# A change to a kernel

A Trainium2 kernel in raw Bass. Each change is traced through the code before it is run; then its result is given, and at the end why.

## The inputs

From the reference program:

~~~python
D_MODEL = 1024
BATCH = 1
SEQ = 2048
DEPTH = 1
GRID_W = 64
CTX_LEN = 256
DN_HEADS = 4
DN_HEAD_DIM = 128
DN_WIDTH = DN_HEADS * DN_HEAD_DIM
DN_CHUNK = 64
DN_CONV_W = 3
HY_WIDTH = 256
HY_BANDS = 16
HY_EMB = 1 + 2 * HY_BANDS
HY_ORDER = 64
HY_CONV_W = 3
HY_TARGET = 1e-2
HY_FAST = 0.3
HY_SLOW = 1.5
SC_WIDTH = 256
SC_CONV_W = 3
N_BRANCH = 3
A_COLS = 4 * DN_WIDTH + 4 * DN_HEADS
B_OFF = A_COLS
C_OFF = B_OFF + 3 * HY_WIDTH
G_OFF = C_OFF + 3 * SC_WIDTH
N_IN = G_OFF + N_BRANCH * D_MODEL
N_EXPERTS = 16
CAPACITY_FACTOR = 2
EXPERT_FF = 768
NORM_EPS = 1e-6
kernel_name = "hybrid_deltanet_hyena_shortconv_ecmoe_diffusion"
~~~

The reference program's inputs, by name, type and shape:

~~~text
x: float32 [1, 2048, 1024]
c: float32 [1, 1024]
ctx: float32 [1, 256, 1024]
c_ctx: float32 [1024]
ada_w: float32 [1, 1024, 6144]
ada_b: float32 [1, 6144]
norm1_g: float32 [1, 1024]
norm2_g: float32 [1, 1024]
w_in: float32 [1, 1024, 6672]
dn_conv_w: float32 [1, 3, 1536]
dn_a_log: float32 [1, 2, 4]
dn_dt_bias: float32 [1, 2, 4]
dn_norm_g: float32 [1, 128]
hy_conv_w: float32 [1, 3, 768]
hy_conv_b: float32 [1, 768]
hy_w1: float32 [1, 33, 64]
hy_b1: float32 [1, 64]
hy_w2: float32 [1, 64, 64]
hy_b2: float32 [1, 64]
hy_w3: float32 [1, 64, 512]
hy_freq: float32 [1, 64]
hy_d_bias: float32 [1, 256]
sc_conv_w: float32 [1, 3, 256]
w_branch_a: float32 [1, 512, 1024]
w_branch_b: float32 [1, 256, 1024]
w_branch_c: float32 [1, 256, 1024]
w_out: float32 [1, 1024, 1024]
router_w: float32 [1, 1024, 16]
exp_w_gate: float32 [1, 16, 1024, 768]
exp_w_up: float32 [1, 16, 1024, 768]
exp_w_down: float32 [1, 16, 768, 1024]
final_norm_g: float32 [1024]
~~~

## The kernel

This version passes the check below. Parts that the changes do not touch are left out, as marked.

~~~python
import math
from contextlib import ExitStack
import numpy as np
import concourse.bass as bass
from concourse import mybir
F32 = mybir.dt.float32
U32 = mybir.dt.uint32
ALU = mybir.AluOpType
ACT = mybir.ActivationFunctionType
AXX = mybir.AxisListType.X
ds = bass.ds
P = 128
D = 1024
KD = D // P
SEQ, CTX = 2048, 256
TOK = CTX + SEQ
TW = 512
NT = SEQ // TW
GRID_W = 64
HEADS, HD = 4, 128
# ... lines 21 to 32 left out
NE, CAP, FF = 16, 256, 768
# ... lines 34 to 38 left out
R_HYW, R_HYB, R_SCW, R_HYD, R_DNW, R_MLP = 41, 59, 65, 71, 73, 109
# ... lines 40 to 95 left out
def build(nc, A, out, stop=99):
    scr = lambda name, shape: nc.dram_tensor(name, shape, F32).ap()
# ... lines 98 to 105 left out
    mod_d = scr("mod_d", (1, 4 * D))
    x1_d, h2_d = scr("x1_d", (SEQ, D)), scr("h2_d", (SEQ, D + NE))
    with ExitStack() as top:
        used = []
        def sem(name):
            used.append(nc.alloc_semaphore(name))
            return used[-1]
        def recycle():
            nc.clear_and_free_semaphores(list(used))
            nc.all_engine_barrier()
            used.clear()
        def sbt(stack, name, shape, dt=F32):
            return stack.enter_context(nc.sbuf_tensor(name, shape, dt))
        PS = [top.enter_context(nc.psum_tensor(f"bank{i}", [P, 512], F32)) for i in range(8)]
# ... lines 120 to 124 left out
        epst = sbt(top, "epst", [P, 1])
# ... lines 126 to 136 left out
        with ExitStack() as st:
# ... lines 138 to 161 left out
            with nc.Block() as block:
# ... lines 163 to 203 left out
                def _(act):
# ... lines 205 to 237 left out
                    def scaled(g):
                        tiles = groups[g][0]
                        act.wait_ge(rstd_ok, g + 1)
                        for j in range(tiles // 2, tiles):
                            last = act.activation(rows_of(g)[:, j, :], rows_of(g)[:, j, :], ACT.Copy, scale=ss[:, g, j:j + 1])
                        last.then_inc(xn_act, 1)
                    def to_hT(g):
# ... lines 245 to 247 left out
                        for k in range(1, KD, 2):
                            act.wait_ge(xT_mm, g * KD + k + 1)
                            act.activation(h_of(k, off, tiles * P), PS[k % 4][:, 0:tiles * P], ACT.Identity,
                                           bias=sh1[:, k, s:s + 1], scale=gain1[:, k, s:s + 1]).then_inc(ev_act, 1)
# ... lines 252 to 277 left out
                def _(dve):
# ... lines 279 to 328 left out
                    bias = cols[:, R_ADAB:R_ADAB + 16].unsqueeze(2).to_broadcast([P, 16, 2])
# ... lines 330 to 335 left out
                    def scaled(g):
                        tiles = groups[g][0]
                        dve.wait_ge(rstd_ok, g + 1)
                        for j in range(tiles // 2):
                            last = dve.tensor_scalar(rows_of(g)[:, j, :], rows_of(g)[:, j, :], ss[:, g, j:j + 1], None, ALU.mult)
                        last.then_inc(xn_dve, 1)
# ... lines 342 to 439 left out
        with ExitStack() as st:
# ... lines 441 to 447 left out
            NMOD, AB = 8, 3
            ada2, acc, n2g, modb = sbt(st, "ada2", [P, 2, KD, 512]), sbt(st, "acc", [P, AB, 512]), sbt(st, "n2g", [P, D]), sbt(st, "modb", [P, 4, D])
# ... lines 450 to 470 left out
            with nc.Block() as block:
                @block.sync
                def _(sp):
# ... lines 474 to 476 left out
                    def store(g):
# ... lines 478 to 484 left out
                        if kind != 2:
                            dst = (qT_d, kT_d, None, sz_d)[kind]
# ... lines 487 to 489 left out
                        if kind in (1, 2):
                            r = turn_no[g]
                            dst = (None, kN_d, vN_d)[kind]
# ... lines 493 to 522 left out
                def _(pe):
# ... lines 524 to 543 left out
                    def turn(g):
                        r, n = turn_no[g], units[g][2]
                        if units[g][1] == 1:
                            pe.wait_ge(yn_ok, norm_no[g] + 1)
                        else:
                            pe.wait_ge(y_ok, g + 1)
                        if r >= 2:
                            pe.wait_ge(nat_ok, r - 1)
                        for j in range(width(n) // P):
                            last = pe.transpose(PS[6 + r % 2][:, j * P:(j + 1) * P], yb[:, g % YB, j * P:(j + 1) * P], eye[:, :])
                        last.then_inc(tr_mm, 1)
# ... lines 555 to 631 left out
                def _(dve):
# ... lines 633 to 655 left out
                    def normed(g):
                        q, w = norm_no[g], width(units[g][2])
                        scale = HD ** -0.5 if units[g][1] == 0 else 1.0
# ... lines 659 to 672 left out
                    def mod_out(b):
# ... lines 674 to 676 left out
                        dst = modb[:, b // 2, b % 2 * 512:(b % 2 + 1) * 512]
# ... lines 678 to 781 left out
        with ExitStack() as st:
# ... lines 783 to 788 left out
            S, R, V, O = big("S", 2), big("R", 2), big("V", 2), big("O", 4)
# ... lines 790 to 1109 left out
        with ExitStack() as st:
# ... lines 1111 to 1119 left out
            with nc.Block() as block:
# ... lines 1121 to 1128 left out
                def _(pe):
                    def turn(h, n):
                        pe.wait_ge(z_ok, h * NT + n + 1)
                        pe.wait_ge(znat_ok, h * NT + n + 1)
                        for j in range(4):
                            last = pe.transpose(PS[4 + n % 2][:, j * P:(j + 1) * P], tmp[:, n % 2, j * P:(j + 1) * P], eye[:, :])
                        last.then_inc(z_tr, 1)
# ... lines 1136 to 1150 left out
                def _(act):
# ... lines 1152 to 1154 left out
                    with act.Fori(0, 2) as h:
                        for u, (kind, n) in enumerate(kinds):
                            sl = slice(n * TW, (n + 1) * TW)
                            if kind == 5:
# ... lines 1159 to 1161 left out
                                act.activation(tm2[:, :], tmp[:, n % 2, :], ACT.Copy,
                                               scale=cols[:, ds(h + (R_SCW + 2), 1)]).then_inc(c1, 1)
# ... lines 1164 to 1167 left out
                            if kind < 3:
# ... lines 1169 to 1172 left out
                                dst = (x0T[:, ds(h, 1), sl].rearrange("p a t -> p (a t)"), x1s[:, sl], tmp[:, n % 2, :])[kind]
                                act.activation(dst, src, ACT.Identity, bias=cols[:, ds(h + (R_HYB + kind * 2), 1)],
                                               scale=cols[:, ds(h + (R_HYW + 6 + kind * 2), 1)]).then_inc(c1, 1)
# ... lines 1176 to 1199 left out
                def _(dve):
# ... lines 1201 to 1203 left out
                    with dve.Fori(0, 2) as h:
                        for u, (kind, n) in enumerate(kinds):
# ... lines 1206 to 1222 left out
                            else:
                                dst = (x0T[:, ds(h, 1), sl].rearrange("p a t -> p (a t)"), x1s[:, sl], tmp[:, n % 2, :])[kind]
# ... lines 1225 to 1308 left out
        with ExitStack() as st:
# ... lines 1310 to 1316 left out
            with nc.Block() as block:
# ... lines 1318 to 1360 left out
                def _(act):
# ... lines 1362 to 1377 left out
                    dst = fb_d.rearrange("r n k c -> (r n) (k c)")
# ... lines 1379 to 1458 left out
        TILES = SEQ // P
# ... lines 1460 to 1548 left out
        with ExitStack() as st:
            raw, S1, S2, S4 = sbt(st, "raw_w", [P, 2, KD, 2 * P]), *[sbt(st, n, [P, 4, P]) for n in ("S1", "S2", "S4")]
            T1, T2, T4 = [sbt(st, n, [P, 4, TW]) for n in ("T1", "T2", "T4")]
            bw = sbt(st, "bw", [P, KD, 2 * P])
            p1s, p5s, u2s = [sbt(st, n, [P, TW]) for n in ("p1s", "p5s", "u2s")]
            sg, mg = sbt(st, "sg_m", [P, 4, TW]), sbt(st, "mg", [P, 4, TW])
            raw_in, bw_in, mg_st = [sem("raw_in0"), sem("raw_in1")], [sem(f"bw_in{j}") for j in range(3)], [sem(f"mg_st{i}") for i in range(4)]
            p1_mm, p5_mm, c11_mm, u2_mm, c12_mm, u3_mm, c21_mm, o_mm = [sem(n) for n in ("p1_mm", "p5_mm", "c11_mm", "u2_mm", "c12_mm", "u3_mm", "c21_mm", "o_mm")]
            s1_ok, s2_ok, s3_ok, s4_ok = [sem(n) for n in ("s1_ok", "s2_ok", "s3_ok", "s4_ok")]
            t1_ok, t2_ok, t3_ok, t4_ok = [sem(n) for n in ("t1_ok", "t2_ok", "t3_ok", "t4_ok")]
            p1s_ok, p5s_ok, u2s_ok, c11_ok, c12_ok, c22_ok = [sem(n) for n in ("p1s_ok", "p5s_ok", "u2s_ok", "c11_ok", "c12_ok", "c22_ok")]
# ... lines 1560 to 1562 left out
            QP = NQ // 2
# ... lines 1564 to 1569 left out
            X, Y, Z = [lambda q, b=b: PS[b + 3 * (q % 2)] for b in range(3)]
            O = lambda q, i: PS[6 + i % 2]
            sums = lambda q: sum(1 for v in quads[:q] if v[2] > 0)
            with nc.Block() as block:
# ... lines 1574 to 1602 left out
                def _(pe):
                    def product(bank, lhs, rhs, first):
                        for k in range(4):
                            mm = pe.matmul(bank[:, :], lhs[:, k, :], rhs[:, k, :], start=first and k == 0, stop=k == 3, skip_group_check=not first)
                        return mm
                    def branch_product(q, i):
# ... lines 1609 to 1615 left out
                        for k in range(nk):
                            mm = pe.matmul(O(q, i)[:, :], bw[:, k0 + k, r * P:(r + 1) * P], src[:, k, (2 * p + c) * TW:(2 * p + c + 1) * TW],
                                           start=(k == 0), stop=(k == nk - 1))
                        mm.then_inc(o_mm, 1)
                    for q in range(NQ):
# ... lines 1621 to 1635 left out
                        pe.wait_ge(s2_ok, q + 1)
                        pe.wait_ge(t2_ok, p + 1)
                        pe.wait_ge(p1s_ok, q + 1)
                        product(X(q), S2, T2, False).then_inc(u2_mm, 1)
                        if q >= 1:
                            branch_product(q - 1, 1)
                        pe.wait_ge(s4_ok, q + 1)
                        pe.wait_ge(p5s_ok, q + 1)
                        product(Z(q), S4, t(p, 1, 1), False).then_inc(c12_mm, 1)
                        if q >= 1:
                            branch_product(q - 1, 2)
                        pe.wait_ge(s3_ok, q + 1)
                        pe.wait_ge(t3_ok, p + 1)
                        pe.wait_ge(u2s_ok, q + 1)
                        product(X(q), w(q, 1, 0), t(p, 0, 1), False).then_inc(u3_mm, 1)
                        if q >= 1:
                            branch_product(q - 1, 3)
                        pe.wait_ge(t4_ok, p + 1)
                        pe.wait_ge(c22_ok, q + 1)
                        product(X(q), w(q, 1, 1), T4, False).then_inc(c21_mm, 1)
# ... lines 1656 to 1658 left out
                def _(act):
                    def kept(dst, bank, mm, ok, q):
                        act.wait_ge(mm, q + 1)
                        act.activation(dst[:, :], bank[:, :], ACT.Copy).then_inc(ok, 1)
                    def gate(q, i, src, ok):
                        act.wait_ge(ok, q + 1)
                        act.activation(sg[:, i, :], src, ACT.Sigmoid).then_inc(sg_ok[i], 1)
                    for q in range(NQ):
                        if q >= 1:
                            act.wait_ge(c11_ok, q)
                        kept(p1s, X(q), p1_mm, p1s_ok, q)
                        if q >= 1:
                            act.wait_ge(c22_ok, q)
                        kept(p5s, Z(q), p5_mm, p5s_ok, q)
                        gate(q, 0, sg[:, 0, :], c11_ok)
                        if q >= 1:
                            act.wait_ge(c12_ok, q)
# ... lines 1676 to 1683 left out
                def _(dve):
                    def gated(q, i):
                        dve.wait_ge(o_mm, 4 * q + i + 1)
                        dve.wait_ge(sg_ok[i], q + 1)
                        if quads[q][2] == 0:
                            if q >= 3:
                                dve.wait_ge(mg_st[i], 16 * (q // 3))
                            dst = mg[:, i, :]
                        else:
                            dst = sg[:, i, :]
                        dve.tensor_tensor(dst, sg[:, i, :], O(q, i)[:, :], ALU.mult).then_inc(pr_ok[i], 1)
                    def summed(q, i, bank, mm, other, other_ok, ok):
                        dve.wait_ge(mm, q + 1)
                        dve.wait_ge(other_ok, q + 1)
                        if q >= 1:
                            dve.wait_ge(pr_ok[i], q)
                        if sums(q):
                            dve.wait_ge(add_ok[i], sums(q))
                        dve.tensor_tensor(sg[:, i, :], bank[:, :], other[:, :], ALU.add).then_inc(ok, 1)
                    def s1(q):
                        dve.wait_ge(raw_in[q % 2], 16 * (q // 2 + 1))
                        if q >= 1:
                            dve.wait_ge(p5_mm, q)
                        dve.tensor_tensor(S1[:, :, :], w(q, 1, 0), w(q, 1, 1), ALU.add).then_inc(s1_ok, 1)
                    def s2(q):
                        dve.wait_ge(s1_ok, q + 1)
                        if q >= 1:
                            dve.wait_ge(u2_mm, q)
                        dve.tensor_tensor(S2[:, :, :], S1[:, :, :], w(q, 0, 0), ALU.subtract).then_inc(s2_ok, 1)
                    def s3(q):
                        dve.wait_ge(s1_ok, q + 1)
                        dve.tensor_tensor(w(q, 1, 0), w(q, 0, 0), w(q, 1, 0), ALU.subtract).then_inc(s3_ok, 1)
                    def s4(q):
                        dve.wait_ge(s2_ok, q + 1)
                        if q >= 1:
                            dve.wait_ge(c12_mm, q)
                        dve.tensor_tensor(S4[:, :, :], w(q, 0, 1), S2[:, :, :], ALU.subtract).then_inc(s4_ok, 1)
                    def t1(p):
                        dve.wait_ge(p5_mm, QP * p)
                        dve.tensor_tensor(T1[:, :, :], t(p, 0, 1), t(p, 0, 0), ALU.subtract).then_inc(t1_ok, 1)
                    def t2(p):
                        dve.wait_ge(t1_ok, p + 1)
                        dve.wait_ge(u2_mm, QP * p)
                        dve.tensor_tensor(T2[:, :, :], t(p, 1, 1), T1[:, :, :], ALU.subtract).then_inc(t2_ok, 1)
                    def t3(p):
                        dve.wait_ge(t1_ok, p + 1)
                        dve.tensor_tensor(t(p, 0, 1), t(p, 1, 1), t(p, 0, 1), ALU.subtract).then_inc(t3_ok, 1)
                    def t4(p):
                        dve.wait_ge(t2_ok, p + 1)
                        dve.wait_ge(c21_mm, QP * p)
                        dve.tensor_tensor(T4[:, :, :], t(p, 1, 0), T2[:, :, :], ALU.subtract).then_inc(t4_ok, 1)
                    s1(0)
# ... lines 1736 to 1740 left out
                    for q in range(NQ + 1):
                        turn = q == QP - 1
                        if q >= 1:
                            gated(q - 1, 0)
                        if q % QP == 0 and q < NQ:
                            t4(q // QP)
                        if q < NQ:
                            summed(q, 0, Y(q), c11_mm, p1s, p1s_ok, c11_ok)
                        if q + 1 < NQ:
                            s1(q + 1)
# ... lines 1751 to 1753 left out
                        if turn:
                            t1(1)
                        if q >= 1:
                            gated(q - 1, 1)
                        if q < NQ:
                            summed(q, 1, Z(q), c12_mm, u2s, u2s_ok, c12_ok)
                        if q + 1 < NQ:
                            s2(q + 1)
                        if turn:
                            t2(1)
                        if q >= 1:
                            gated(q - 1, 2)
                        if q + 1 < NQ:
                            s4(q + 1)
                        if q < NQ:
                            summed(q, 2, X(q), u3_mm, p5s, p5s_ok, c22_ok)
                        if turn:
                            t3(1)
                        if q >= 1:
                            gated(q - 1, 3)
                @block.gpsimd
                def _(pool):
                    for q in range(NQ):
                        if quads[q][2] == 0:
                            continue
                        for i in range(4):
                            pool.wait_ge(pr_ok[i], q + 1)
                            pool.tensor_tensor(mg[:, i, :], mg[:, i, :], sg[:, i, :], ALU.add).then_inc(add_ok[i], 1)
        if stop == 12:
            return
        yst.close()
        PH.close()
        fst = top.enter_context(ExitStack())
        aff = sbt(fst, "aff", [P, TILES, NE])
        rt = sbt(fst, "rt", [P, N_RT])
        rt_in, mb_in = sem("rt_in"), sem("mb_in")
# ... lines 1790 to 1806 stand in the diff
                    def load_mt(m):
                        sp.dma_start(mt[:, m % 2], mg_d[:, :, m * 2 * P:(m + 1) * 2 * P].rearrange("k p t -> p k t")).then_inc(mt_in[m % 2], 16)
# ... lines 1809 to 1845 stand in the diff
                            pe.wait_ge(h2_cp, t)
                        for k in range(KD):
                            last = pe.transpose(PS[4 + k // 4][:, k % 4 * P:(k % 4 + 1) * P], h2[:, t % HB, k * P:(k + 1) * P], eye[:, :])
                        last.then_inc(h2_tr, 1)
                    def route(t):
                        pe.wait_ge(h2_cp, t + 1)
                        if t == 0:
                            pe.wait_ge(rw_in, 32)
                        if t >= 1:
                            pe.wait_ge(ex_ok, t)
# ... lines 1856 to 1889 stand in the diff
                            dve.wait_ge(h2_st[t % HB], 16 * (t // HB))
# ... lines 1891 to 1921 stand in the diff
                            act.wait_ge(lg_mm, t - 1)
# ... lines 1923 to 1954 stand in the diff
            affS, votes = sbt(st, "affS", [P, 2, P]), sbt(st, "votes", [P, 1])
            cand, up, full = sbt(st, "cand", [P, 3, 1], U32), sbt(st, "up", [P, 1], U32), sbt(st, "full", [P, 1], U32)
            thrB, cnt = sbt(st, "thrB", [P, P]), sbt(st, "cnt", [P, 4])
            need, zsum = sbt(st, "need", [P, NE]), sbt(st, "zsum", [P, 16])
            slotu, digu, digf = sbt(st, "slotu", [P, TILES, NE], U32), sbt(st, "digu", [P, 2, TILES, NE], U32), sbt(st, "digf", [P, 2, TILES, NE])
            affS_tr, affS_ok, c0_ok, voted, vote_mm, full_ok, pair_ok, cand_ok = sem("affS_tr"), sem("affS_ok"), sem("c0_ok"), sem("voted"), sem("vote_mm"), sem("full_ok"), sem("pair_ok"), sem("cand_ok")
            thrB_ok, thr_tr, cnt_ok, cntB_ok, mask_ok, pos_mm, d_ch = sem("thrB_ok"), sem("thr_tr"), sem("cnt_ok"), sem("cntB_ok"), sem("mask_ok"), sem("pos_mm"), sem("d_ch")
            hot_ok, list_mm, z_ch, spread_ok, idx_mm, slots_ok, aff_st = sem("hot_ok"), sem("list_mm"), sem("z_ch"), sem("spread_ok"), sem("idx_mm"), sem("slots_ok"), sem("aff_st")
            wgu = sbt(st, "wgu", [P, 2, 2, KD, FF])
            wd = sbt(st, "wd", [P, FT, D])
            xe, xeT = sbt(st, "xe", [P, 2, 2, D + NE]), sbt(st, "xeT", [P, 2, KD, CAP])
            hid, sgm, gm1 = sbt(st, "hid_e", [P, FT, CAP]), sbt(st, "sgm", [P, 2, CAP]), sbt(st, "gm1", [P, 2, CAP])
            ye = sbt(st, "ye", [P, 2, D])
# ... lines 1968 to 1973 left out
            mask = hid[:, 0:2, :].rearrange("p g (t e) -> p g t e", e=NE)
            least, slot, chosen = [hid[:, r, :].rearrange("p (t e) -> p t e", e=NE) for r in (2, 3, 4)]
# ... lines 1976 to 1978 left out
            with nc.Block() as block:
                @block.sync
                def _(sp):
                    sp.dma_start(h2_d[:, D:D + NE].rearrange("(t p) e -> p t e", p=P), aff[:, :, :]).then_inc(aff_st, 16)
                    with sp.Fori(0, NE // 2) as i:
# ... lines 1984 to 1991 left out
                def _(dve):
# ... lines 1993 to 2001 left out
                    def threshold():
# ... lines 2003 to 2006 left out
                        for i in range(BITS):
# ... lines 2008 to 2011 left out
                            dve.tensor_scalar(hits[:, 0:2, :], affS[:, :, :], c.bitcast(F32), 0.0, ALU.is_ge, ALU.add, accum_out=votes[:, :]).then_inc(voted, 1)
# ... lines 2013 to 2020 left out
                    def slots():
                        thr = cand[:, BITS % 3, :].bitcast(F32)
                        dve.tensor_copy(thrB[:, :], thr.to_broadcast([P, P])).then_inc(thrB_ok, 1)
                        for g, op in enumerate((ALU.is_gt, ALU.is_equal)):
                            for h in range(2):
                                dve.tensor_scalar(hits[:, 2 * g + h, :], affS[:, h, :], thr, 0.0, op, ALU.add, accum_out=cnt[:, 2 * g + h:2 * g + h + 1]).then_inc(cnt_ok, 1)
                        dve.wait_ge(cnt_ok, 4)
                        dve.tensor_copy(cntB[:, :, :], cnt[:, :].unsqueeze(2).to_broadcast([P, 4, P])).then_inc(cntB_ok, 1)
                        dve.wait_ge(thr_tr, 1)
                        limit = PS[2][:, 0:NE].unsqueeze(1).to_broadcast([P, TILES, NE])
                        for g, op in enumerate((ALU.is_gt, ALU.is_equal)):
                            dve.tensor_tensor(mask[:, g], aff[:, :, :], limit, op).then_inc(mask_ok, 1)
# ... lines 2033 to 2043 left out
                        link(dve.scalar_tensor_tensor(slot[:, :, :], chosen[:, :, :], -2.0 * CAP, slot[:, :, :], ALU.mult, ALU.add))
                        link(dve.tensor_scalar(slotu[:, :, :], slot[:, :, :], 2.0 * CAP, None, ALU.add))
# ... lines 2046 to 2048 left out
                    def one_hot(g):
# ... lines 2050 to 2052 left out
                        index = rt[:, T_IDX:T_IDX + TILES].unsqueeze(2).to_broadcast([P, TILES, 8])
# ... lines 2054 to 2057 left out
                    def listed(g):
# ... lines 2059 to 2065 left out
                        dve.tensor_reduce(zsum[:, :], own[:, :, :].rearrange("p e b -> p b e"), AXX, ALU.add).then_inc(z_ch, 1)
                        dve.wait_ge(z_ch, 2 * g + 2)
                        dve.tensor_tensor(spread[:, :, :], row, zsum[:, :].unsqueeze(1).to_broadcast([P, 8, 16]), ALU.mult).then_inc(spread_ok, 1)
# ... lines 2069 to 2077 left out
                    with dve.Fori(0, NE // 2) as i:
                        for b in range(2):
# ... lines 2080 to 2086 left out
                            for m in range(4):
                                j, c = m // 2, m % 2
                                dve.wait_ge(dn_mm, at * 4 + m + 1)
                                g2 = modb[:, 3, c * 512:(c + 1) * 512]
                                dve.scalar_tensor_tensor(ye[:, j, c * 512:(c + 1) * 512], PS[6 + c][:, :], xe[:, b, j, ds(at + D, 1)], g2,
                                                         ALU.mult, ALU.mult).then_inc(ye_ok, 1)
                @block.scalar
                def _(act):
                    def to_sbuf(at, b):
                        for k2 in range(KD // 2):
                            act.wait_ge(xe_tr, at * 4 + k2 + 1)
                            act.activation(xeT[:, b, 2 * k2:2 * k2 + 2, :].rearrange("p k t -> p (k t)"), PS[k2][:, :], ACT.Copy).then_inc(xe_cp, 1)
                    def expert(i, b, more):
# ... lines 2100 to 2102 left out
                            act.wait_ge(gs_ok, at * FT + f + 1)
                            act.activation(sgm[:, f % 2, :], PS[4 + f % 2][:, 0:CAP], ACT.Sigmoid).then_inc(sg_ok, 1)
                        if more:
                            to_sbuf(at + 1, 1 - b)
                    to_sbuf(0, 0)
                    with act.Fori(0, NE // 2 - 1) as i:
                        for b in range(2):
                            expert(i, b, True)
                    expert(NE // 2 - 1, 0, True)
                    expert(NE // 2 - 1, 1, False)
                @block.tensor
                def _(pe):
                    def threshold():
# ... lines 2116 to 2122 stand in the diff
                    def slots():
                        pe.wait_ge(thrB_ok, 1)
                        pe.transpose(PS[2][:, 0:P], thrB[:, :], eye[:, :]).then_inc(thr_tr, 1)
                        pe.wait_ge(cntB_ok, 1)
                        for g in range(2):
                            for h in range(2):
                                pe.matmul(PS[3 + g][:, 0:17 * NE], cntB[:, 2 * g + h, :], rt[:, (T_E0, T_E1)[h]:(T_E0, T_E1)[h] + 17 * NE], start=(h == 0), stop=False)
                        for g in range(2):
                            pe.wait_ge(mask_ok, g + 1)
                            pe.matmul(PS[3 + g][:, 0:TILES * NE], rt[:, T_SU:T_SU + P], mask[:, g].rearrange("p t e -> p (t e)"), start=False, stop=True).then_inc(pos_mm, 1)
                    def lists(g):
                        pe.wait_ge(hot_ok, 32 * g + 32)
# ... lines 2135 to 2140 left out
                    def turn(i, b, at):
                        pe.wait_ge(xe_in[b], i * 32 + 32)
                        for k2 in range(KD // 2):
                            for k in (2 * k2, 2 * k2 + 1):
                                for j in range(2):
                                    last = pe.transpose(PS[k2][:, (k % 2 * 2 + j) * P:(k % 2 * 2 + j + 1) * P], xe[:, b, j, k * P:(k + 1) * P], eye[:, :])
                            last.then_inc(xe_tr, 1)
                    def expert(i, b, more):
# ... lines 2149 to 2158 left out
                        if more:
                            turn(i + b, 1 - b, at + 1)
# ... lines 2161 to 2177 left out
                    turn(0, 0, 0)
                    lists(1)
                    with pe.Fori(0, NE // 2 - 1) as i:
                        for b in range(2):
                            expert(i, b, True)
                    expert(NE // 2 - 1, 0, True)
                    expert(NE // 2 - 1, 1, False)
                @block.gpsimd
                def _(pool):
# ... lines 2187 to 2196 left out
                    with pool.Fori(0, NE // 2) as i:
                        for b in range(2):
                            at = i * 2 + b
                            gather(ds((at + 1) % NE, 1), 1 - b, at + 2)
                            for j in range(2):
                                pool.wait_ge(ye_ok, at * 4 + j * 2 + 2)
                                plainly(pool)
                                pool.indirect_dma_start(x1_d, bass.IndirectOffsetOnAxis(idc[:, b, j:j + 1], 0), ye[:, j, :], None,
                                                        compute_op=ALU.add).then_inc(ye_st, 16)
                            pool.wait_ge(ye_st, at * 32 + 32)
                            pool.sem_inc(ye_free, 1)
                    pool.wait_ge(xe_in[0], 32 * (NE // 2 + 1))
        if stop == 15:
            return
        with ExitStack() as st:
# ... lines 2212 to 2214 left out
            with nc.Block() as block:
# ... lines 2216 to 2229 left out
                def _(act):
                    act.preload_act_table_set("natural_log_exp_and_others")
                    def square(t):
# ... lines 2233 to 2235 left out
                        act.activation(sqf[:, t % 2, :], x1b[:, t, :], ACT.Square, accum_out=sf[:, t, :]).then_inc(n_sq, 1)
                    square(0)
                    for t in range(TILES):
                        act.wait_ge(n_sq, t + 1)
                        act.activation(sf[:, t, :], sf[:, t, :], ACT.Ln, bias=epst[:, 0:1], scale=1.0 / D).then_inc(n_ln, 1)
# ... lines 2241 to 2243 left out
                        act.activation(sf[:, t, :], sf[:, t, :], ACT.Exp, scale=-0.5).then_inc(n_rt, 1)
# ... lines 2245 to 2259 left out
~~~

## The check

Each version is built for the chip and then run in the instruction-level simulator with its race detector on. The run must end, and the outputs must be finite and agree with the reference within bounds. A version can fail by a data race, a semaphore race, a deadlock, NaN or inf, wrong values, a read of memory that it has not written, or a refusal by the build. The simulator fills memory that was never written with NaN and refuses most reads of bytes that still belong to an earlier tile.

## Change 1, to the kernel above

~~~diff
--- before.py
+++ after.py
@@ -1790,17 +1790,30 @@
         fgb = sbt(fst, "fgb", [P, D])
         modb = sbt(fst, "mods", [P, 4, D])
         with ExitStack() as st:
-            XB, HB = 3, 3
+            XB, HB, NP = 4, 3, TILES // 2
             wo, rw = sbt(st, "wo", [P, KD, D]), sbt(st, "rw", [P, KD, NE])
+            S1, S2, S4 = [sbt(st, n, [P, 4, P]) for n in ("S1_o", "S2_o", "S4_o")]
+            T1, T2, T4 = [sbt(st, n, [P, 4, 512]) for n in ("T1_o", "T2_o", "T4_o")]
+            p1s, p5s, u2s = [sbt(st, n, [P, 512]) for n in ("p1s_o", "p5s_o", "u2s_o")]
             mt = sbt(st, "mt", [P, 2, KD, 2 * P])
             xt, x1 = sbt(st, "xt", [P, 2, D]), sbt(st, "x1", [P, XB, D])
             sqx, h2, h2T = sbt(st, "sqx", [P, D]), sbt(st, "h2", [P, HB, D]), sbt(st, "h2T", [P, 2, KD, P])
             s1 = sbt(st, "s1", [P, XB, 1])
             mx, sm = sbt(st, "mx", [P, 2, 1]), sbt(st, "sm", [P, 2, 1])
             wo_in, rw_in, mt_in, xt_in = [sem("wo_in0"), sem("wo_in1")], sem("rw_in"), [sem("mt_in0"), sem("mt_in1")], [sem("xt_in0"), sem("xt_in1")]
-            wo_mm, g_ok, x1_ok, x1_st, h2_st = sem("wo_mm"), sem("g_ok"), sem("x1_ok"), [sem(f"x1_st{b}") for b in range(XB)], [sem(f"h2_st{b}") for b in range(HB)]
+            x1_st, h2_st = [sem(f"x1_st{b}") for b in range(XB)], [sem(f"h2_st{b}") for b in range(HB)]
+            p1_mm, p5_mm, c11_mm, u2_mm, c12_mm, u3_mm, c21_mm = [sem(n + "_o") for n in ("p1_mm", "p5_mm", "c11_mm", "u2_mm", "c12_mm", "u3_mm", "c21_mm")]
+            s1_ok, s2_ok, s3_ok, s4_ok = [sem(n + "_o") for n in ("s1_ok", "s2_ok", "s3_ok", "s4_ok")]
+            b11_ok, b12_ok, b21_ok, b22_ok, t1_ok, t2_ok, t3_ok, t4_ok = [sem(n + "_o") for n in ("b11_ok", "b12_ok", "b21_ok", "b22_ok", "t1_ok", "t2_ok", "t3_ok", "t4_ok")]
+            p1s_ok, p5s_ok, u2s_ok, c11_ok, c12_ok, c22_ok, c21_ok, xa_ok = [sem(n + "_o") for n in ("p1s_ok", "p5s_ok", "u2s_ok", "c11_ok", "c12_ok", "c22_ok", "c21_ok", "xa_ok")]
             s_sq, s_ln, s_rt, hm_ok, h2_ok, h2_tr, h2_cp = sem("s_sq"), sem("s_ln"), sem("s_rt"), sem("hm_ok"), sem("h2_ok"), sem("h2_tr"), sem("h2_cp")
             lg_mm, mx_ch, ex_ok, rc_ch, aff_ok = sem("lg_mm"), sem("mx_ch"), sem("ex_ok"), sem("rc_ch"), sem("aff_ok")
+            X, Y, Z = lambda m: PS[m % 2], PS[2], PS[3]
+            def a(m, r, c):
+                return mt[:, m % 2, 4 * c:4 * c + 4, r * P:(r + 1) * P]
+            def b(r, c):
+                return wo[:, 4 * r:4 * r + 4, c * 512:(c + 1) * 512]
+            half = lambda v, t, c: v[:, c * 512:(c + 1) * 512]
             with nc.Block() as block:
                 @block.sync
                 def _(sp):
@@ -1809,37 +1822,39 @@
                     def load_xt(t):
                         sp.dma_start(xt[:, t % 2], A["x"][0, t * P:(t + 1) * P, :]).then_inc(xt_in[t % 2], 16)
                     w = A["w_out"][0].rearrange("(k p) c -> p k c", p=P)
+                    sp.dma_start(modb[:, :, :].rearrange("p a b -> p (a b)"), mod_d.to_broadcast([P, 4 * D])).then_inc(mb_in, 16)
                     load_mt(0)
                     for c in range(2):
                         sp.dma_start(wo[:, :, c * 512:(c + 1) * 512], w[:, :, c * 512:(c + 1) * 512]).then_inc(wo_in[c], 16)
+                    load_mt(1)
                     load_xt(0)
-                    sp.dma_start(modb[:, :, :].rearrange("p a b -> p (a b)"), mod_d.to_broadcast([P, 4 * D])).then_inc(mb_in, 16)
                     load_xt(1)
-                    load_mt(1)
                     sp.dma_start(rw[:, :, :], A["router_w"][0].rearrange("(k p) c -> p k c", p=P)).then_inc(rw_in, 16)
                     sp.dma_start(fgb[:, :], A["final_norm_g"].unsqueeze(0).to_broadcast([P, D])).then_inc(rw_in, 16)
                     sp.dma_start(rt[:, :], A["t_rt"]).then_inc(rt_in, 16)
                     for t in range(TILES):
-                        sp.wait_ge(x1_ok, t + 1)
+                        m = t // 2
+                        sp.wait_ge(xa_ok, t + 1)
+                        if t % 2:
+                            sp.wait_ge(c21_ok, m + 1)
                         sp.dma_start(x1_d[t * P:(t + 1) * P, :], x1[:, t % XB, :]).then_inc(x1_st[t % XB], 16)
                         if t + 2 < TILES:
                             load_xt(t + 2)
-                        if t % 2 == 1 and t // 2 + 2 < TILES // 2:
-                            sp.wait_ge(wo_mm, 2 * t + 2)
-                            load_mt(t // 2 + 2)
+                        if t % 2 and m + 2 < NP:
+                            load_mt(m + 2)
                         sp.wait_ge(h2_ok, t + 1)
                         sp.dma_start(h2_d[t * P:(t + 1) * P, 0:D], h2[:, t % HB, :]).then_inc(h2_st[t % HB], 16)
-                    for b in range(XB):
-                        sp.wait_ge(x1_st[b], 16 * len(range(b, TILES, XB)))
-                    for b in range(HB):
-                        sp.wait_ge(h2_st[b], 16 * len(range(b, TILES, HB)))
+                    sp.wait_ge(rt_in, 16)
+                    for q in range(XB):
+                        sp.wait_ge(x1_st[q], 16 * len(range(q, TILES, XB)))
+                    for q in range(HB):
+                        sp.wait_ge(h2_st[q], 16 * len(range(q, TILES, HB)))
                 @block.tensor
                 def _(pe):
-                    def out_half(t, c):
-                        for k in range(KD):
-                            last = pe.matmul(PS[2 * (t % 2) + c][:, :], mt[:, t // 2 % 2, k, t % 2 * P:(t % 2 + 1) * P], wo[:, k, c * 512:(c + 1) * 512],
-                                             start=(k == 0), stop=(k == KD - 1))
-                        last.then_inc(wo_mm, 1)
+                    def product(bank, lhs, rhs, first):
+                        for k in range(4):
+                            mm = pe.matmul(bank[:, :], lhs[:, k, :], rhs[:, k, :], start=first and k == 0, stop=k == 3, skip_group_check=not first)
+                        return mm
                     def turn(t):
                         pe.wait_ge(h2_ok, t + 1)
                         if t >= 1:
@@ -1856,34 +1871,84 @@
                         for k in range(KD):
                             last = pe.matmul(PS[6][:, 0:NE], h2T[:, t % 2, k, :], rw[:, k, :], start=(k == 0), stop=(k == KD - 1))
                         last.then_inc(lg_mm, 1)
-                    for t in range(TILES + 2):
-                        if t < TILES:
-                            if t % 2 == 0:
-                                pe.wait_ge(mt_in[t // 2 % 2], 16 * (t // 4 + 1))
-                            if t >= 2:
-                                pe.wait_ge(g_ok, 2 * t - 2)
-                            if t == 0:
-                                pe.wait_ge(wo_in[0], 16)
-                            out_half(t, 0)
-                        if t >= 2:
-                            route(t - 2)
-                        if t < TILES:
-                            if t == 0:
-                                pe.wait_ge(wo_in[1], 16)
-                            out_half(t, 1)
-                        if 1 <= t <= TILES:
-                            turn(t - 1)
+                    for m in range(NP):
+                        pe.wait_ge(mt_in[m % 2], 16 * (m // 2 + 1))
+                        if m == 0:
+                            pe.wait_ge(b11_ok, 1)
+                        if m >= 2:
+                            pe.wait_ge(c21_ok, m - 1)
+                        product(X(m), a(m, 0, 0), b(0, 0), True).then_inc(p1_mm, 1)
+                        if m == 0:
+                            pe.wait_ge(t1_ok, 1)
+                        pe.wait_ge(s1_ok, m + 1)
+                        if m >= 1:
+                            pe.wait_ge(c12_ok, m)
+                        product(Z, S1, T1, True).then_inc(p5_mm, 1)
+                        if m >= 1:
+                            turn(2 * m - 2)
+                            pe.wait_ge(c11_ok, m)
+                        if m == 0:
+                            pe.wait_ge(b21_ok, 1)
+                        product(Y, a(m, 0, 1), b(1, 0), True).then_inc(c11_mm, 1)
+                        if m == 0:
+                            pe.wait_ge(t2_ok, 1)
+                        pe.wait_ge(s2_ok, m + 1)
+                        pe.wait_ge(p1s_ok, m + 1)
+                        product(X(m), S2, T2, False).then_inc(u2_mm, 1)
+                        if m >= 1:
+                            turn(2 * m - 1)
+                        if m == 0:
+                            pe.wait_ge(b22_ok, 1)
+                        pe.wait_ge(s4_ok, m + 1)
+                        pe.wait_ge(p5s_ok, m + 1)
+                        product(Z, S4, b(1, 1), False).then_inc(c12_mm, 1)
+                        if m >= 1:
+                            route(2 * m - 2)
+                        if m == 0:
+                            pe.wait_ge(t3_ok, 1)
+                        pe.wait_ge(s3_ok, m + 1)
+                        pe.wait_ge(u2s_ok, m + 1)
+                        product(X(m), a(m, 1, 0), b(0, 1), False).then_inc(u3_mm, 1)
+                        if m >= 1:
+                            route(2 * m - 1)
+                        if m == 0:
+                            pe.wait_ge(t4_ok, 1)
+                        pe.wait_ge(c22_ok, m + 1)
+                        product(X(m), a(m, 1, 1), T4, False).then_inc(c21_mm, 1)
+                    for t in (TILES - 2, TILES - 1):
+                        turn(t)
+                        route(t)
                 @block.vector
                 def _(dve):
-                    def gated(t, c):
-                        if (t, c) == (0, 0):
-                            dve.wait_ge(mb_in, 16)
-                        dve.wait_ge(wo_mm, 2 * t + c + 1)
-                        if c == 0 and t >= XB:
+                    def weighted(r, c, ok):
+                        dve.wait_ge(wo_in[c], 16)
+                        dve.tensor_tensor(b(r, c), b(r, c), modb[:, 0, c * 512:(c + 1) * 512].unsqueeze(1).to_broadcast([P, 4, 512]), ALU.mult).then_inc(ok, 1)
+                    def summed(m, r, c, bank, mm, other, other_ok, ok):
+                        t = 2 * m + r
+                        dve.wait_ge(mm, m + 1)
+                        dve.wait_ge(other_ok, m + 1)
+                        if t >= XB:
                             dve.wait_ge(x1_st[t % XB], 16 * (t // XB))
                             dve.wait_ge(hm_ok, t - XB + 1)
-                        dve.tensor_tensor(x1[:, t % XB, c * 512:(c + 1) * 512], PS[2 * (t % 2) + c][:, :], modb[:, 0, c * 512:(c + 1) * 512],
-                                          ALU.mult).then_inc(g_ok, 1)
+                        dve.tensor_tensor(half(x1[:, t % XB], t, c), bank[:, :], other[:, :], ALU.add).then_inc(ok, 1)
+                    def sum1(m):
+                        dve.wait_ge(mt_in[m % 2], 16 * (m // 2 + 1))
+                        if m >= 1:
+                            dve.wait_ge(p5_mm, m)
+                        dve.tensor_tensor(S1[:, :, :], a(m, 1, 0), a(m, 1, 1), ALU.add).then_inc(s1_ok, 1)
+                    def sum2(m):
+                        dve.wait_ge(s1_ok, m + 1)
+                        if m >= 1:
+                            dve.wait_ge(u2_mm, m)
+                        dve.tensor_tensor(S2[:, :, :], S1[:, :, :], a(m, 0, 0), ALU.subtract).then_inc(s2_ok, 1)
+                    def sum3(m):
+                        dve.wait_ge(s1_ok, m + 1)
+                        dve.tensor_tensor(a(m, 1, 0), a(m, 0, 0), a(m, 1, 0), ALU.subtract).then_inc(s3_ok, 1)
+                    def sum4(m):
+                        dve.wait_ge(s2_ok, m + 1)
+                        if m >= 1:
+                            dve.wait_ge(c12_mm, m)
+                        dve.tensor_tensor(S4[:, :, :], a(m, 0, 1), S2[:, :, :], ALU.subtract).then_inc(s4_ok, 1)
                     def scaled(t):
                         dve.wait_ge(s_rt, t + 1)
                         if t >= HB:
@@ -1891,31 +1956,70 @@
                             dve.wait_ge(h2_tr, t - HB + 1)
                         dve.scalar_tensor_tensor(h2[:, t % HB, :], x1[:, t % XB, :], s1[:, t % XB, :], modb[:, 2, :], ALU.mult, ALU.mult).then_inc(hm_ok, 1)
                     def softmax(t):
-                        b = t % 2
+                        q = t % 2
                         dve.wait_ge(lg_mm, t + 1)
-                        dve.reduce_max(mx[:, b, :], PS[6][:, 0:NE], axis=AXX).then_inc(mx_ch, 1)
+                        dve.reduce_max(mx[:, q, :], PS[6][:, 0:NE], axis=AXX).then_inc(mx_ch, 1)
                         dve.wait_ge(mx_ch, t * 2 + 1)
-                        dve.tensor_scalar(mx[:, b, :], mx[:, b, :], -1.0, None, ALU.mult).then_inc(mx_ch, 1)
+                        dve.tensor_scalar(mx[:, q, :], mx[:, q, :], -1.0, None, ALU.mult).then_inc(mx_ch, 1)
                         dve.wait_ge(ex_ok, t + 1)
-                        dve.reciprocal(sm[:, b, :], sm[:, b, :]).then_inc(rc_ch, 1)
+                        dve.reciprocal(sm[:, q, :], sm[:, q, :]).then_inc(rc_ch, 1)
                         dve.wait_ge(rc_ch, t + 1)
-                        dve.tensor_scalar(aff[:, t, :], aff[:, t, :], sm[:, b, :], None, ALU.mult).then_inc(aff_ok, 1)
-                    for t in range(TILES + 2):
-                        if t < TILES:
-                            gated(t, 0)
-                        if t >= 2:
-                            softmax(t - 2)
-                        if t < TILES:
-                            gated(t, 1)
-                        if t < TILES:
-                            scaled(t)
+                        dve.tensor_scalar(aff[:, t, :], aff[:, t, :], sm[:, q, :], None, ALU.mult).then_inc(aff_ok, 1)
+                    dve.wait_ge(mb_in, 16)
+                    weighted(0, 0, b11_ok)
+                    sum1(0)
+                    weighted(0, 1, b12_ok)
+                    dve.wait_ge(b11_ok, 1)
+                    dve.wait_ge(b12_ok, 1)
+                    dve.tensor_tensor(T1[:, :, :], b(0, 1), b(0, 0), ALU.subtract).then_inc(t1_ok, 1)
+                    weighted(1, 0, b21_ok)
+                    sum2(0)
+                    weighted(1, 1, b22_ok)
+                    dve.wait_ge(b22_ok, 1)
+                    dve.wait_ge(t1_ok, 1)
+                    dve.tensor_tensor(T2[:, :, :], b(1, 1), T1[:, :, :], ALU.subtract).then_inc(t2_ok, 1)
+                    sum4(0)
+                    sum3(0)
+                    dve.tensor_tensor(b(0, 1), b(1, 1), b(0, 1), ALU.subtract).then_inc(t3_ok, 1)
+                    dve.wait_ge(b21_ok, 1)
+                    dve.wait_ge(t2_ok, 1)
+                    dve.tensor_tensor(T4[:, :, :], b(1, 0), T2[:, :, :], ALU.subtract).then_inc(t4_ok, 1)
+                    for m in range(NP):
+                        if m >= 1:
+                            scaled(2 * m - 1)
+                        summed(m, 0, 0, Y, c11_mm, p1s, p1s_ok, c11_ok)
+                        if m + 1 < NP:
+                            sum1(m + 1)
+                            sum3(m + 1)
+                        summed(m, 0, 1, Z, c12_mm, u2s, u2s_ok, c12_ok)
+                        if m + 1 < NP:
+                            sum2(m + 1)
+                        if m >= 1:
+                            softmax(2 * m - 2)
+                        summed(m, 1, 1, X(m), u3_mm, p5s, p5s_ok, c22_ok)
+                        if m + 1 < NP:
+                            sum4(m + 1)
+                        scaled(2 * m)
+                        if m >= 1:
+                            softmax(2 * m - 1)
+                        t = 2 * m + 1
+                        dve.wait_ge(xt_in[1], 16 * (m + 1))
+                        summed(m, 1, 0, X(m), c21_mm, half(xt[:, 1], t, 0), mt_in[0], c21_ok)
+                    scaled(TILES - 1)
+                    softmax(TILES - 2)
+                    softmax(TILES - 1)
                 @block.scalar
                 def _(act):
                     act.preload_act_table_set("natural_log_exp_and_others")
+                    def kept(dst, bank, mm, used, ok, m):
+                        act.wait_ge(mm, m + 1)
+                        if m >= 1:
+                            act.wait_ge(used, m)
+                        act.activation(dst[:, :], bank[:, :], ACT.Copy).then_inc(ok, 1)
                     def exponent(t):
-                        b = t % 2
+                        q = t % 2
                         act.wait_ge(mx_ch, t * 2 + 2)
-                        act.activation(aff[:, t, :], PS[6][:, 0:NE], ACT.Exp, bias=mx[:, b, :], accum_out=sm[:, b, :]).then_inc(ex_ok, 1)
+                        act.activation(aff[:, t, :], PS[6][:, 0:NE], ACT.Exp, bias=mx[:, q, :], accum_out=sm[:, q, :]).then_inc(ex_ok, 1)
                     def to_sbuf(t):
                         act.wait_ge(h2_tr, t + 1)
                         if t >= 2:
@@ -1923,32 +2027,56 @@
                         act.activation(h2T[:, t % 2, 0:4, :].rearrange("p k t -> p (k t)"), PS[4][:, :], ACT.Copy)
                         act.activation(h2T[:, t % 2, 4:8, :].rearrange("p k t -> p (k t)"), PS[5][:, :], ACT.Copy).then_inc(h2_cp, 1)
                     def rms(t):
-                        b = t % XB
-                        act.wait_ge(x1_ok, t + 1)
-                        act.activation(sqx[:, :], x1[:, b, :], ACT.Square, accum_out=s1[:, b, :]).then_inc(s_sq, 1)
+                        q = t % XB
+                        act.wait_ge(xa_ok, t + 1)
+                        if t % 2:
+                            act.wait_ge(c21_ok, t // 2 + 1)
+                        if t >= 1:
+                            act.wait_ge(s_sq, t)
+                        act.activation(sqx[:, :], x1[:, q, :], ACT.Square, accum_out=s1[:, q, :]).then_inc(s_sq, 1)
                         act.wait_ge(s_sq, t + 1)
-                        act.activation(s1[:, b, :], s1[:, b, :], ACT.Ln, bias=epst[:, 0:1], scale=1.0 / D).then_inc(s_ln, 1)
+                        act.activation(s1[:, q, :], s1[:, q, :], ACT.Ln, bias=epst[:, 0:1], scale=1.0 / D).then_inc(s_ln, 1)
                         act.wait_ge(s_ln, t + 1)
-                        act.activation(s1[:, b, :], s1[:, b, :], ACT.Exp, scale=-0.5).then_inc(s_rt, 1)
-                    for t in range(TILES + 2):
-                        if t >= 2:
-                            exponent(t - 2)
-                        if 1 <= t <= TILES:
-                            to_sbuf(t - 1)
-                        if t < TILES:
-                            rms(t)
+                        act.activation(s1[:, q, :], s1[:, q, :], ACT.Exp, scale=-0.5).then_inc(s_rt, 1)
+                    for m in range(NP):
+                        kept(p1s, X(m), p1_mm, c11_ok, p1s_ok, m)
+                        kept(p5s, Z, p5_mm, c22_ok, p5s_ok, m)
+                        if m >= 1:
+                            to_sbuf(2 * m - 2)
+                        kept(u2s, X(m), u2_mm, c12_ok, u2s_ok, m)
+                        if m >= 1:
+                            to_sbuf(2 * m - 1)
+                            exponent(2 * m - 2)
+                        rms(2 * m)
+                        if m >= 1:
+                            exponent(2 * m - 1)
+                        rms(2 * m + 1)
+                    for t in (TILES - 2, TILES - 1):
+                        to_sbuf(t)
+                        exponent(t)
                 @block.gpsimd
                 def _(pool):
-                    pool.wait_ge(mb_in, 16)
-                    for t in range(TILES):
-                        b = t % XB
-                        pool.wait_ge(g_ok, 2 * t + 2)
-                        pool.wait_ge(xt_in[t % 2], 16 * (t // 2 + 1))
-                        pool.tensor_tensor(x1[:, b, :], x1[:, b, :], xt[:, t % 2, :], ALU.add).then_inc(x1_ok, 1)
+                    def shifted(t):
                         pool.wait_ge(hm_ok, t + 1)
                         pool.tensor_tensor(h2[:, t % HB, :], h2[:, t % HB, :], modb[:, 1, :], ALU.add).then_inc(h2_ok, 1)
+                    pool.wait_ge(mb_in, 16)
+                    for m in range(NP):
+                        if m >= 1:
+                            shifted(2 * m - 1)
+                        for t, ok in ((2 * m, c12_ok), (2 * m + 1, c22_ok)):
+                            q = t % XB
+                            pool.wait_ge(ok, m + 1)
+                            pool.wait_ge(xt_in[t % 2], 16 * (m + 1))
+                            if t % 2 == 0:
+                                pool.wait_ge(c11_ok, m + 1)
+                                pool.tensor_tensor(x1[:, q, :], x1[:, q, :], xt[:, 0, :], ALU.add).then_inc(xa_ok, 1)
+                            else:
+                                pool.tensor_tensor(half(x1[:, q], t, 1), half(x1[:, q], t, 1), half(xt[:, 1], t, 1), ALU.add).then_inc(xa_ok, 1)
+                        shifted(2 * m)
+                    shifted(TILES - 1)
         if stop == 13:
             return
+        recycle()
         idxP = sbt(fst, "idxP", [P, 2, NE], U32)
         with ExitStack() as st:
             BITS = 30
@@ -2116,7 +2244,6 @@
                         for h in range(2):
                             last = pe.transpose(PS[0][:, h * P:(h + 1) * P], aff[:, h * 8:(h + 1) * 8, :].rearrange("p t e -> p (t e)"), eye[:, :])
                         last.then_inc(affS_tr, 1)
-                        pe.wait_ge(rt_in, 16)
                         for i in range(BITS):
                             pe.wait_ge(voted, i + 1)
                             pe.matmul(PS[1][:, 0:1], rt[:, T_BLK:T_BLK + P], votes[:, :], start=True, stop=True).then_inc(vote_mm, 1)
~~~

### Trace

1. The hunks in order.
   - Allocation: XB goes 3 to 4. S1/S2/S4 (2 KiB per partition each), T1/T2/T4 (8 KiB each), p1s/p5s/u2s (2 KiB each) and about 30 semaphores are added. Banks are X = PS[m%2], Y = PS[2], Z = PS[3].
   - sync: modb loads first, and stores wait xa_ok plus c21_ok. load_mt follows c21_ok, and rt_in is waited at the end.
   - tensor: seven products per 256-row pair m, with turn and route interleaved.
   - vector: gate folded into wo, then sums, x1 quadrants, scaled and softmax.
   - scalar: three bank copies, reordered work, and an s_sq wait.
   - gpsimd: adds x to three quadrants.
   - After the block: `recycle()`. The expert stage loses `pe.wait_ge(rt_in, 16)`.

2. Is the algebra right? S1=A21+A22, S2=S1-A11, S4=A12-S2, and a(1,0) becomes A11-A21=S3. T1=B12-B11, T2=B22-T1, b(0,1) becomes B22-B12=T3, T4=B21-T2.
   - X holds P1, then P1+S2T2=U2, then U2+S3T3=U3, then U3+A22·T4=C21.
   - C11=Y+p1s. Z=P5+S4·B22, so C12=Z+u2s. C22=U3+p5s.
   - These are Winograd's identities with the sign carried in T4. `a` takes k blocks 4c..4c+3 and `b` takes 4r..4r+3, which match.
   - The gate scales columns of B, and all T terms are linear in gated B. Values are right up to fp32 rounding.

3. Space. The pool is wo 32, rw 0.5, S 6, T 24, small 6, mt 16, xt 8, x1 16, sqx 4, h2 12, h2T 8: 132.5 KiB. The expert stage in the same place holds wgu 96, wd 24, xe about 16, xeT 16, hid 6 and ye 8, already 166 KiB, and it fits. Space closes.

4. Names. `X, Y, Z = lambda m: PS[m % 2], PS[2], PS[3]` parses as a three-tuple whose first member is the lambda. `b` is now a function of build. The engine bodies that used b as an integer (softmax, rms, exponent, the sync tail, pool) were renamed to q, and later stages bind their own b in nested functions. Whether NP or half is used earlier in build is left out.

5. Prologue on DVE. weighted(0,0) and (0,1) wait wo_in[0] and wo_in[1]. T1 waits b11_ok and b12_ok. T2 waits b22_ok and t1_ok. The in-place T3 follows that t1_ok wait, so T1's read of b(0,1) is finished. T4 waits b21_ok and t2_ok. PE at m=0 waits b11, t1, b21, t2, b22, t3 and t4 before each first use. No DVE step here needs PE, so no cycle starts.

6. Banks. Could a bank be rewritten while read?
   - X(m): p1 waits c21_ok ≥ m-1, the last reader at m-2. u2 waits p1s_ok, u3 waits u2s_ok, c21 waits c22_ok.
   - Z: p5 waits c12_ok ≥ m, and c12 waits p5s_ok m+1. Y: c11 waits c11_ok ≥ m.
   - Only p1, p5 and c11 set start, once per bank per m. Later products accumulate on set has_written bits, as the Trainium skill's PSUM page describes, and that page permits a synchronised mid-group read.
   - Turns use banks 4 and 5, logits bank 6. No collision.

7. SBUF operands.
   - S1: sum1(m+1) waits p5_mm m+1. Its DVE reader sum2(m) completed, since sum4(m) waited s2_ok.
   - S2: sum2(m+1) waits u2_mm m+1. The reader sum4(m) is covered because summed C12 waited c12_mm, which followed PE's s4_ok wait.
   - S4: waits c12_mm m+1.
   - a(m,1,0): sum3 waits s1_ok, and PE reads it only after s3_ok.
   - p1s, p5s and u2s are rewritten after c11_ok, c22_ok and c12_ok ≥ m.
   - mt: `load_mt(m + 2)` follows c21_ok m+1, which implies all products of m, and those waited on s1 to s4.

8. x1 and xt. At t=4 (m=2), summed waits x1_st[0] ≥ 16 and hm_ok ≥ 1. hm_ok for tile 0 follows s_rt, so ACT's read is over too. At t=15: x1_st[3] ≥ 48 and hm_ok ≥ 12. Even tiles: pool waits c12_ok and c11_ok, then adds the whole row. Odd tiles: pool touches only columns 512..1023, while DVE writes 0..511 with xt already added. The store and rms wait both xa_ok and c21_ok. xt[:,1] is reloaded only after both, and DVE waited xt_in[1] ≥ 16(m+1).

9. Odd operand: `summed(m, 1, 0, X(m), c21_mm, half(xt[:, 1], t, 0), mt_in[0], c21_ok)` waits mt_in[0] ≥ m+1, at most 8, on a DMA semaphore. The skill's DMA page warns that intermediate values say nothing about the data. Can another increment meet it? sum1(0) on the same engine already waited mt_in[0] ≥ 16, so the wait was met before it is issued, whatever load is in flight. The xt data rests on the xt_in[1] wait. It is a dummy wait and harmless.

10. Deadlock walk, m=1.
    - DVE: scaled(1) needs rms(1), which needs c21_ok 1 and xa_ok 2, all from m=0.
    - PE: p1, p5, turn(0) (h2_ok 1 from scaled(0)), c11, u2 (p1s), turn(1) (h2_ok 2, h2_cp 1), c12, route(0), u3 (u2s), route(1) (h2_cp 2, ex_ok 1).
    - ACT: p1s, p5s, to_sbuf(0), u2s, to_sbuf(1), exponent(0), rms(2), exponent(1), rms(3).
    - DVE softmax(0) waits lg_mm 1, issued before u3, then ex_ok 1, which needs only turn(1) and mx_ch. C22 follows, so c21 is released. scaled(2) needs xa_ok 3, available after c12_ok. softmax(1) needs route(1), which precedes c21.
    - Nothing waits backwards.

11. Middle and last trips. scaled(2m-1) needs h2_tr ≥ 2m-3 from turn(2m-4), an earlier pair. scaled(2m) needs turn(2m-3). sum1(m+1) needs load_mt(m+1), issued at sync t=2m-1, which needs only pair m-1. Tail: scaled(15), turn(14), to_sbuf(14), route(14), softmax(14)/exponent(14), then turn(15) (h2_cp 15) and route(15) (ex_ok 15). Pool's stream ends with shifted(15), which turn(15) waits for, and sync's last DMA is the last h2 store.

12. ACT and small tiles. sqx is rewritten after s_sq ≥ t. s1[q] is rewritten after x1 was released by hm_ok. aff, mx and sm keep their chain: ex_ok frees mx and PS[6] before the next route.

13. recycle. Are increments outstanding at the clear? x1_st, h2_st and rt_in are waited by sync. mt_in is waited by PE and DVE, wo_in and mb_in by DVE, rw_in 32 by PE, xt_in by pool and DVE. The removed rt_in wait is replaced by the one before the block ends. A hidden later wait on mb_in or rw_in would hang. Those lines are left out, and no printed line waits on either. Semaphore supply: about 27 more are added here, but the expert stage's roughly 50 now come after the freeing, so the peak does not rise.

14. Engine legality. Every DVE op has at most one PSUM input, pool touches SBUF only, and both-SBUF inputs start at partition 0. The extra rounding from seven products is near 1e-6; it could flip an expert choice only at a near tie.

15. No fault was found. The riskiest new access is DVE's in-place rewrite of a(m,1,0), closed by `dve.wait_ge(s1_ok, m + 1)` and PE's `pe.wait_ge(s3_ok, m + 1)`. Left over are unseen waits after recycle and a tie in routing. The forecast is a pass.

Verdict before the run: it passes the check (chance of passing: 84 in 100).

### Result

The version passed the check. It also gave the right result on a Trainium2 chip.

## Why change 1 passed

A near version deadlocked:

~~~text
DeadlockException: Deadlock detected!
simulate(): machine quiescent with 9 timeline(s) still parked — deadlock:
  Core 0: PL waits for DVE, DVE waits for PE, PE waits for PL.
  The program has branches, so an instruction said to be still to come may never run.
  Core 0: PL is stuck at I-13612 (EventSemaphore, just before kernel.py:2070): c12_ok_o (Sem200) is 1 and must be >= 2. DVE I-12936 (TensorTensor, kernel.py:1933) would add 1, but comes 1 instruction after I-12935, where DVE is stuck; 6 more instructions would add to it.
[cut]
~~~

From that version to this one:

~~~diff
--- before.py
+++ after.py
@@ -2062,4 +2062,6 @@
                     pool.wait_ge(mb_in, 16)
                     for m in range(NP):
+                        if m >= 1:
+                            shifted(2 * m - 1)
                         for t, ok in ((2 * m, c12_ok), (2 * m + 1, c22_ok)):
                             q = t % XB
@@ -2071,6 +2073,5 @@
                             else:
                                 pool.tensor_tensor(half(x1[:, q], t, 1), half(x1[:, q], t, 1), half(xt[:, 1], t, 1), ALU.add).then_inc(xa_ok, 1)
-                            if t >= 1:
-                                shifted(t - 1)
+                        shifted(2 * m)
                     shifted(TILES - 1)
         if stop == 13:
~~~

The easiest place to break is Pool's order of `shifted` against its adds. On PE, `turn(2 * m - 1)` stands before the `c12_mm` product and waits `h2_ok` ≥ 2m. Only `shifted` increments `h2_ok`, and DVE's `summed(m, 0, 1, Z, c12_mm, ...)` produces `c12_ok` m+1. Pool must therefore run `shifted(2 * m - 1)` before it waits for `c12_ok` m+1. The line `shifted(2 * m - 1)` at the head of the trip does so; it needs only `hm_ok` 2m, from the `scaled(2 * m - 1)` that opens DVE's trip. `shifted(2 * m)` may come last, because `turn(2 * m)` belongs to the next pair.

The near version called `shifted(t - 1)` after each add from t = 1 on, so `shifted(1)` stood behind the `c12_ok` ≥ 2 wait of t = 2. The message names that point: Pool with `c12_ok_o` at 1 needing 2, and DVE one instruction before I-12936, which would add it. DVE's wait is likely `c12_mm` ≥ 2, and PE's likely `h2_ok` ≥ 2 in `turn(1)`; the part of the message that is shown gives neither semaphore. The cycle is Pool, DVE, PE, Pool. The rule comes from the code and the message: an engine's wait holds back everything behind it in its stream.

The trace in hindsight. The forecast was right, but the deciding order was never traced. Step 10 should have carried it: its m=1 walk lists DVE, PE and ACT, has no Pool row, and still ends "Nothing waits backwards".

Step 10 is false in "h2_ok 1 from scaled(0)": `scaled` increments `hm_ok`; Pool's `shifted(0)` increments `h2_ok`. The same link for tile 1, from `shifted(1)` to `h2_ok` ≥ 2, closes the near version's cycle.

Step 13's "roughly 50" semaphores rests on left-out lines; 22 are printed in the three `sem` lists. Its doubt about later waits after `recycle()`, step 4's about earlier names and step 14's about a routing tie are settled by the pass, the last for the inputs run. Step 14's "near 1e-6" is a guess.

To carry over. When a pipeline is reordered across engines, write a row for every engine in the deadlock walk, and check that each increment a consumer needs stands before any wait whose producer lies behind that consumer.
